# A change to a kernel

A Trainium2 kernel in raw Bass. Each change is traced through the code before it is run; then its result is given, and at the end why.

## The inputs

From the reference program:

~~~python
D_MODEL = 1024
BATCH = 1
SEQ = 512
DEPTH = 1
HEAD_DIM = 64
NSA_HEADS = 8
NSA_KV_GROUPS = 2
NSA_HPG = NSA_HEADS // NSA_KV_GROUPS
CMP_BLOCK = 32
CMP_STRIDE = 16
CMP_HIDDEN = 256
SEL_BLOCK = 64
SEL_TOPK = 16
NSA_WINDOW = 512
Q_BLOCK = 128
FORCE_SCORE = 1e6
DIL_GROUPS = ((128, 1), (512, 4), (2048, 16))
DIL_HPG = 4
DIL_HEADS = DIL_HPG * len(DIL_GROUPS)
DIL_BLOCK = 128
D_FF = -(-8 * D_MODEL // (3 * 256)) * 256
NSA_Q = NSA_HEADS * HEAD_DIM
NSA_KV = 3 * 2 * NSA_KV_GROUPS * HEAD_DIM
NSA_GATE = NSA_HEADS * 3
DIL_QKV = 3 * DIL_HEADS * HEAD_DIM
MERGE_GATE = 2 * D_MODEL
IN_SPLITS = tuple(int(c) for c in np.cumsum([NSA_Q, NSA_KV, NSA_GATE, DIL_QKV]))
D_IN = NSA_Q + NSA_KV + NSA_GATE + DIL_QKV + MERGE_GATE
NSA_OUT = NSA_HEADS * HEAD_DIM
DIL_OUT = DIL_HPG * HEAD_DIM
N_ALIBI = NSA_HEADS + DIL_HEADS
EPS = 1e-6
NEG_INF = -1e30
TINY = 1e-30
kernel_name = "hybrid_nsa_dilated_alibi_trunk"
_drawn_inputs = setup_inputs
def setup_inputs(seed: int = 0) -> dict:
    key = jax.random.key(seed)
    ks = jax.random.split(key, 16)
    def nrm(k, shape, fan):
        return jax.random.normal(k, shape, jnp.float32) * (fan ** -0.5)
    def gain(k, shape):
        return 1.0 + 0.01 * jax.random.normal(k, shape, jnp.float32)
    return {
        "x": jax.random.normal(ks[0], (BATCH, SEQ, D_MODEL), jnp.float32),
        "norm_mix": gain(ks[1], (DEPTH, D_MODEL)),
        "w_in": nrm(ks[2], (DEPTH, D_MODEL, D_IN), D_MODEL),
        "pe_k": 0.1 * jax.random.normal(ks[3], (DEPTH, CMP_BLOCK, HEAD_DIM), jnp.float32),
        "pe_v": 0.1 * jax.random.normal(ks[4], (DEPTH, CMP_BLOCK, HEAD_DIM), jnp.float32),
        "w_ck1": nrm(ks[5], (DEPTH, CMP_BLOCK * HEAD_DIM, CMP_HIDDEN), CMP_BLOCK * HEAD_DIM),
        "w_ck2": nrm(ks[6], (DEPTH, CMP_HIDDEN, HEAD_DIM), CMP_HIDDEN),
        "w_cv1": nrm(ks[7], (DEPTH, CMP_BLOCK * HEAD_DIM, CMP_HIDDEN), CMP_BLOCK * HEAD_DIM),
        "w_cv2": nrm(ks[8], (DEPTH, CMP_HIDDEN, HEAD_DIM), CMP_HIDDEN),
        "w_up_nsa": nrm(ks[9], (DEPTH, NSA_OUT, D_MODEL), NSA_OUT),
        "w_up_dil": nrm(ks[10], (DEPTH, DIL_OUT, D_MODEL), DIL_OUT),
        "w_out": nrm(ks[11], (DEPTH, D_MODEL, D_MODEL), D_MODEL),
        "norm_ffn": gain(ks[12], (DEPTH, D_MODEL)),
        "w_ffn_in": nrm(ks[13], (DEPTH, D_MODEL, 2 * D_FF), D_MODEL),
        "w_ffn_out": nrm(ks[14], (DEPTH, D_FF, D_MODEL), D_FF),
        "norm_final": gain(ks[15], (D_MODEL,)),
    }
def setup_inputs(seed=0):
    import zlib
    import numpy as np
    out = dict(_drawn_inputs(seed))
    spreads = {}
    factors = {'norm_mix': 8.0, 'pe_k': 8.0, 'pe_v': 10.514, 'norm_ffn': 33.077, 'norm_final': 32.717}
    for name, (base, spread) in spreads.items():
        noise = np.random.default_rng([zlib.crc32(name.encode()), seed]).standard_normal(out[name].shape)
        drawn = base * np.exp(spread * noise) if base else spread * noise
        out[name] = __import__('jax').numpy.asarray(drawn.astype(out[name].dtype))
    for name, factor in factors.items():
        out[name] = (out[name] * factor).astype(out[name].dtype)
    return out
~~~

## The kernel

This version passes the check below. Parts that the changes do not touch are left out, as marked.

~~~python
from contextlib import ExitStack
import concourse.bass as bass
from concourse import mybir
F32 = mybir.dt.float32
F32R = mybir.dt.float32r
I32 = mybir.dt.int32
ALU = mybir.AluOpType
ACT = mybir.ActivationFunctionType
AX = mybir.AxisListType
P = 128
D = 1024
S = 512
KC = D // P
TT = S // P
HD = 64
NH = 8
NG = 3
# ... lines 18 to 26 stand in the diff
PARTS_ORDER = (0, 2, 1, 6, 3, 7, 4, 8, 5, 9, 10)
SUMS_ORDER = (2, 3, 4, 5, 6, 7)
BY_POOL = 2
A_BESIDE = {0: (("sums", 2),), 1: (("parts", 6),), 2: (("parts", 3), ("sums", 3)), 3: (("parts", 7),),
            4: (("parts", 4), ("sums", 4)), 5: (("parts", 8),), 6: (("parts", 5), ("sums", 5)), 7: (("parts", 9),),
# ... lines 32 to 42 left out
QSCALE = HD ** -0.5
# ... lines 44 to 48 left out
VA_N = 280
U_CMP, U_QB, U_KB, U_VB, U_QA, U_KA, U_VA, U_GM, U_UP, U_WO, U_IN = 0, 1, 4, 7, 10, 12, 13, 14, 22, 26, 30
SLOT = KC * VA_N
TILES = [(u, a) for u in range(U_UP) for a in range(4 if u in (7, 8, 9, 13) else 2)]
FIRST_TILE = {u: TILES.index((u, 0)) for u in range(U_UP)}
# ... lines 54 to 69 left out
def schedule():
# ... lines 71 to 106 left out
    halves = []
# ... lines 108 to 117 left out
    halves = [(n, 4 * h) for n in tile for h in range(2)]
# ... lines 119 to 173 left out
def trunk(nc, x, norm_mix, w_in, pe_k, pe_v, w_ck1, w_ck2, w_cv1, w_cv2, w_up_nsa, w_up_dil,
          w_out, norm_ffn, w_ffn_in, w_ffn_out, norm_final, out, scratch):
    with ExitStack() as ctx:
        def sem(name):
            return ctx.enter_context(nc.semaphore(name))
        def at(name, shape, offset, dt=F32):
            return nc.alloc_sbuf_tensor_at(name, [P, *shape], dt, offset=offset)
        A = BASE
# ... lines 182 to 184 left out
        C = B + 6 * 4 * SLOT
        Dd = C + 16384
        G = Dd + 36864
        H = G + 4 * 4400
# ... lines 189 to 232 left out
        cvec = at("cvec", [48], G + 15360)
# ... lines 234 to 243 left out
        rrow = at("rrow", [S], H + 12288)
# ... lines 245 to 253 left out
        hhi, hlo = (at(f"h_{k}", [KC, S], Dd + o, F32R) for k, o in (("hi", 0), ("lo", 16384)))
# ... lines 255 to 283 left out
        gs = at("gate_scaled", [2, S], H + 4096)
# ... lines 285 to 292 left out
        thi = at("t_hi", [4, 4, 256], C, F32R)
        tlo = at("t_lo", [4, 4, 256], A + 45056, F32R)
        t7 = at("t_sums", [4, 4, 256], A + 45056)
# ... lines 296 to 299 left out
        ps = [twin[i // 2][:, i % 2, :] for i in range(8)]
# ... lines 301 to 307 left out
        hi_done, lo_done, w_used = sem("hi_done"), sem("lo_done"), sem("w_used")
# ... lines 309 to 314 left out
        r_ready, r_spread, rrow_ready, ones_ready = (
            sem(k) for k in ("r_ready", "r_spread", "rrow_ready", "ones_ready"))
# ... lines 317 to 331 left out
            sem(k) for k in ("cs_ready", "cs_added", "cs_sub", "cs_exp", "cp_ready", "ct_ready", "pct_ready"))
        cbias_ready, vc_zeroed, vc_ready = (sem(k) for k in ("cbias_ready", "vc_zeroed", "vc_ready"))
        gate_tanh, gate_ready = sem("gate_tanh"), sem("gate_ready")
        s_ready, s_max, s_exp, p_ready, t_ready, t_evac, o_ready, y_evac = (
# ... lines 336 to 342 stand in the diff
        ab_ready, m_sum, m_hi, m_lo = (sem(k) for k in ("ab_ready", "m_sum", "m_hi", "m_lo"))
        wo_ready, x2_sum, x2_ss, h_turned, h_hi, h_lo = (
            sem(k) for k in ("wo_ready", "x2_sum", "x2_ss", "h_turned", "h_hi", "h_lo"))
        gu_ready, g_scaled, gu_tanh, gt_mul, gu_free = (
            sem(k) for k in ("gu_ready", "g_scaled", "gu_tanh", "gt_mul", "gu_free"))
# ... lines 348 to 357 left out
        def split_part(u):
            first = 16 if u == U_IN else 0
            return slice(first, first + unit_parts(u)[1])
        def unit_used(u):
# ... lines 362 to 367 left out
            if u < U_IN - 1:
# ... lines 369 to 372 left out
        def a_sums_of(eng, p, done, count):
            dst = a_added[p]
            eng.wait_ge(gu_free, 2 * p + 4)
            eng.tensor_tensor(dst[:, 0], a_quarter(p, 1, 0), a_quarter(p, 1, 1), ALU.add).then_inc(done, 1)
            eng.tensor_tensor(dst[:, 1], a_quarter(p, 1, 0), a_quarter(p, 0, 0), ALU.subtract).then_inc(done, 1)
            eng.wait_ge(done, count + 2)
            eng.tensor_tensor(dst[:, 2], dst[:, 1], a_quarter(p, 1, 1), ALU.add).then_inc(done, 1)
            eng.wait_ge(done, count + 3)
            eng.tensor_tensor(dst[:, 3], a_quarter(p, 0, 1), dst[:, 2], ALU.subtract).then_inc(done, 1)
# ... lines 382 to 409 left out
        def _(sp_):
            w_in_v = w_in[0].rearrange("(k p) n -> p k n", p=P)
            def load(u):
                if u >= 2:
                    sp_.wait_ge(lo_done, u - 1)
                full = raw_full[u % 2]
                if u < U_UP:
                    dst = slot_view(raw, u, KC, VA_N if u == U_VA else 256)
# ... lines 418 to 424 left out
                    else:
                        c = C_KC if u == U_CMP else C_QB + 256 * (u - U_QB) if u < U_QA else C_GM + 256 * (u - U_GM)
                        for k in (0, 4):
                            sp_.dma_start(dst[:, k:k + 4, :], w_in_v[:, k:k + 4, c:c + 256]).then_inc(full, 16)
                        return
                    for a, b, c in cuts:
                        sp_.dma_start(dst[:, :, a:b], w_in_v[:, :, c:c + b - a]).then_inc(full, 16)
                elif u < U_WO:
                    cols = slice(256 * (u - U_UP), 256 * (u - U_UP) + 256)
                    dst = slot_view(raw, u, 6, 256)
                    for t in range(2):
                        src = w_up_nsa[0, 256 * t:256 * t + 256, cols].rearrange("(j d) n -> d j n", d=HD)
                        sp_.dma_start(dst[HD * t:HD * t + HD, 0:4, :], src).then_inc(full, 16)
                    src = w_up_dil[0, :, cols].rearrange("(t p) n -> p t n", p=P)
                    sp_.dma_start(dst[:, 4:6, :], src).then_inc(full, 16)
                else:
                    dst = slot_view(raw, u, 2, D)
                    for k in range(2):
                        r = 256 * (u - U_WO) + P * k
                        sp_.dma_start(dst[:, k, :], w_out[0, r:r + P, :]).then_inc(full, 16)
# ... lines 445 to 498 left out
            def load_in(s, j, count):
                sp_.wait_ge(lo_done, count)
                dst = slot_view(raw, s, KC, 256)
# ... lines 502 to 508 left out
            sp_.dma_start(x2_rows, x2[:]).then_inc(x2_out, 16)
# ... lines 510 to 512 left out
            def load_out(n):
                if n < 2:
                    sp_.wait_ge(lo_done, U_IN + FT - 1 + n)
# ... lines 516 to 521 left out
            for n in range(OUT_N):
                load_out(n)
                if n == 12:
                    sp_.wait_ge(x2_out, 16)
# ... lines 526 to 540 left out
        def _(pool):
            steps = [0]
            def link(ins):
                steps[0] += 1
                ins.then_inc(pool_step, 1)
                pool.wait_ge(pool_step, steps[0])
# ... lines 547 to 559 left out
            pool.wait_ge(n_turned, KC)
# ... lines 561 to 574 left out
            for r in range(4):
                rows = slice(CMP * r, CMP * r + CMP)
                pool.tensor_copy(vcst[rows, r, :, :], vc[rows, :, :]).then_inc(vc_ready, 1)
            for f in range(KC):
# ... lines 579 to 602 stand in the diff
                    pool.wait_ge(*multiplied(u - 2))
                pool.tensor_tensor(s7[s][:, 0], w[:, 0:4, P:256], w[:, 4:8, P:256], ALU.add).then_inc(s_sums, 1)
                pool.wait_ge(s_sums, 4 * k + 1)
                pool.tensor_tensor(s7[s][:, 1], s7[s][:, 0], w[:, 0:4, 0:P], ALU.subtract).then_inc(s_sums, 1)
                if u - 2 in SEVEN:
                    pool.wait_ge(m_done, 7 * sevens(u - 2) + 6)
                pool.tensor_tensor(s7[s][:, 2], w[:, 0:4, 0:P], w[:, 0:4, P:256], ALU.subtract).then_inc(s_sums, 1)
                pool.wait_ge(*multiplied(u - 2))
                pool.wait_ge(s_sums, 4 * k + 2)
                pool.tensor_tensor(s7[s][:, 3], w[:, 4:8, 0:P], s7[s][:, 1], ALU.subtract).then_inc(s_sums, 1)
            pool.wait_ge(m_done, 7 * sevens(FT - 2) + 7)
            a_sums_of(pool, 2, s_sums, 4 * N7)
            pool.wait_ge(m_done, 7 * len(SEVEN) - 1)
            a_sums_of(pool, 3, s_sums, 4 * N7 + 4)
            pool.memset(zeros[1].bitcast(F32), 0.0).then_inc(zeros_ready, 1)
            pool.wait_ge(parts_lo, PARTS_ORDER.index(8) + 1)
            pool.memset(zeros[0].bitcast(F32), 0.0).then_inc(zeros_ready, 1)
        @block.scalar
        def _(act):
# ... lines 622 to 632 left out
            def first_split_hi(q):
                part = slice(512 * q, 512 * q + 512)
                act.wait_ge(first_raw[q], 16)
                act.copy(whi[0][:, part], raw[0][:, part]).then_inc(hi_done if q == 3 else first_hi, 1)
            def second_split_hi(h):
                part = slice(1024 * h, 1024 * h + 1024)
# ... lines 639 to 647 left out
            def turned_hi(k):
                act.wait_ge(n_turned, k + 1)
                act.activation(nhi[:, k, :], ps[k % 4][:], ACT.Copy, scale=cvec[:, k:k + 1]).then_inc(n_hi, 1)
# ... lines 651 to 670 left out
            def tile(n):
# ... lines 672 to 679 left out
                elif by_act(n):
# ... lines 681 to 683 left out
                    if u == U_VA:
                        act.activation(gate[:, a, :], b[:, 256:VA_N], ACT.Tanh, scale=rhalf[:, 0, a:a + 1]).then_inc(gate_tanh, 1)
                        if a == 0:
                            act.wait_ge(v_rows_out[1], 16)
                    dst = va[:, a, :] if u == U_VA else vb[:, 0, a, :] if u == U_VB else vnat[u - U_VB - 1][:, a, :]
                    act.activation(dst, b[:, 0:256], ACT.Copy, scale=st[:, 3, a:a + 1]).then_inc(tile_evac_act, 1)
            def gate_of_merge(n):
                act.wait_ge(tile_evac_dve, evac_count(n))
                f = 2 * (TILES[n][0] - U_GM) + TILES[n][1]
                act.activation(gm[:, f, :], gm[:, f, :], ACT.Tanh, scale=0.5).then_inc(gm_tanh, 1)
            def cmp_hidden():
                act.wait_ge(h_ready, 1)
                act.activation(th[:], ps[2][:, 0:CH], ACT.Tanh, scale=0.5).then_inc(h_tanh, 1)
# ... lines 697 to 786 left out
            for f in range(KC):
# ... lines 788 to 791 left out
            for u in range(U_WO + 1, U_IN + 1):
                split_hi(u)
            def square_x2(t):
                act.wait_ge(x2_sum, 2 * t + 2)
# ... lines 796 to 801 stand in the diff
                    for k in range(4 * half, 4 * half + 4):
# ... lines 803 to 810 stand in the diff
                if u >= 2:
                    act.wait_ge(*multiplied(u - 2))
                else:
                    act.wait_ge(gu_ready, 1)
                act.copy(whi[s][:, 0:2048], raw[s][:, 0:2048]).then_inc(hi_done, 1)
            def plain_hi(u):
                s = u % 2
                act.wait_ge(raw_full[s], raw_count(U_IN + u))
                same = [v for v in SEVEN if v < u and v % 2 == s]
                if same:
                    act.wait_ge(m_done, 7 * sevens(same[-1]) + 3)
                w = slot_view(raw, s, KC, 256)
                act.copy(ahi7[s][0][:], w[:, :, 0:P]).then_inc(wa_hi, 1)
                act.copy(ahi7[s][1][:], w[:, 4:8, P:256]).then_inc(wa_hi, 1)
            def sums_hi(u, half):
# ... lines 826 to 829 left out
                pair = slice(2 * half, 2 * half + 2)
# ... lines 831 to 835 left out
                    act.wait_ge(u2_made, k)
                    act.wait_ge(g_sums, k)
                act.copy(m1u4u3[:, 0, :], ps[4 * (u % 2) + 1][:, 0:256]).then_inc(m1_out, 1)
            def tanh_gate(u):
# ... lines 840 to 866 stand in the diff
                    if u + 1 in SEVEN:
                        plain_hi(u + 1)
                        sums_hi(u + 1, 0)
                        sums_hi(u + 1, 1)
                elif u + 1 in SEVEN:
                    plain_hi(u + 1)
                    tanh_gate(u - 1)
                    sums_hi(u + 1, 0)
                    sums_hi(u + 1, 1)
                else:
                    tanh_gate(u - 1)
                    unit_hi(u + 1)
            def w_parts_hi(n):
                act.wait_ge(out_raw[n % 2], 16 * (n // 2 + 1))
                act.wait_ge(*slot_used(n))
                first = 1 if OUT_STEPS[n][2] else 0
                act.copy(w_block(out_whi, n)[:, first:4], w_block(raw, n)[:, first:4]).then_inc(wa_hi, 1)
# ... lines 884 to 888 left out
            def a_parts_hi(p):
                act.wait_ge(gu_free, 2 * p + 4)
                if p in (0, 2):
                    act.wait_ge(m_done, 7 * sevens(FT - 2) + 3)
                elif p == 1:
                    act.wait_ge(m_done, 7 * len(SEVEN) - 2)
                else:
                    act.wait_ge(m_done, 7 * len(SEVEN))
                if p == 10:
                    act.wait_ge(parts_lo, PARTS_ORDER.index(3) + 1)
                dst = a_parts[p][0]
                if p in (2, 3, 4, 5):
                    act.copy(dst[:, 0], a_quarter(p, 0, 0))
                    act.copy(dst[:, 1:3].rearrange("p b c -> p (b c)"), actt[:, 2 * p + 1, :]).then_inc(parts_hi, 1)
# ... lines 903 to 905 left out
            def a_sums_hi(p):
# ... lines 907 to 911 left out
                if p == 2:
                    act.wait_ge(m_done, 7 * len(SEVEN) - 1)
                elif p == 6:
                    act.wait_ge(parts_lo, PARTS_ORDER.index(4) + 1)
                elif p == 7:
                    act.wait_ge(parts_lo, PARTS_ORDER.index(5) + 1)
# ... lines 918 to 977 left out
            def final_scale(t):
# ... lines 979 to 981 left out
                act.activation(xg[:, t, :], xg[:, t, :], ACT.Copy, scale=st[:, 3, t:t + 1]).then_inc(fin_ready, 1)
# ... lines 983 to 995 left out
            act.activation(xg[:, 3, 0:512], xg[:, 3, 0:512], ACT.Copy, scale=st[:, 3, 3:4]).then_inc(fin_ready, 1)
# ... lines 997 to 999 left out
        def _(dve):
            steps = [0]
            def link(ins):
                steps[0] += 1
                ins.then_inc(dve_step, 1)
                dve.wait_ge(dve_step, steps[0])
            def split_lo(u):
                dve.wait_ge(hi_done, u + 1)
                n = unit_parts(u)[1]
                dve.tensor_tensor(wlo[u % 2][:, split_part(u)], raw[u % 2][:, 0:n], whi[u % 2][:, split_part(u)].bitcast(F32),
                                  ALU.subtract).then_inc(lo_done, 1)
# ... lines 1011 to 1023 left out
            def spread_r(norm, bank):
                dve.wait_ge(r_spread, norm + 1)
                dve.tensor_copy(rrow[:], ps[bank][:]).then_inc(rrow_ready, 1)
                dve.wait_ge(rrow_ready, norm + 1)
            dve.memset(ones[:], 1.0).then_inc(ones_ready, 1)
            dve.wait_ge(rows_turned, 1)
            dve.tensor_copy(cvec[:, 0:16], ps[4][:, 0:16]).then_inc(cvec_ready, 1)
            dve.wait_ge(cvec_ready, 1)
            def first_split_lo(q):
# ... lines 1033 to 1037 left out
                dve.tensor_tensor(wlo[0][:, part], raw[0][:, part], whi[0][:, part].bitcast(F32),
                                  ALU.subtract).then_inc(lo_done if q == 3 else first_lo, 1)
            def second_split_lo(h):
# ... lines 1041 to 1046 left out
                ins.then_inc(lo_done if h else second_lo, 1)
            def turned_x_lo(k):
                dve.wait_ge(n_hi, k + 1)
                dve.scalar_tensor_tensor(out=nlo[:, k, :], in0=ps[k % 4][:], scalar=cvec[:, k:k + 1],
                                         in1=nhi[:, k, :].bitcast(F32), op0=ALU.mult, op1=ALU.subtract).then_inc(n_lo, 1)
# ... lines 1052 to 1066 left out
            dve.tensor_copy(cvec[:, 16:48], ps[6][:, 0:32]).then_inc(codes_ready, 1)
# ... lines 1068 to 1121 left out
            def tile(n):
# ... lines 1123 to 1125 left out
                if u == U_CMP:
# ... lines 1127 to 1129 left out
                    dst = ctmp[:, a, :].rearrange("p (s q c) -> p c q s", s=2, q=8)
# ... lines 1131 to 1135 left out
                elif not by_act(n):
                    dve.wait_ge(tile_ready, n - 1)
                    src, row = ps[TILE_BANK[n]][:], rrow[:]
                    if u < U_VB:
                        g = (u - U_QB) % 3
                        dst = (qb if u < U_KB else kb)[:, 2 * g + a, :]
                        if g:
                            dst = dst.rearrange("p (r t) -> p r t", r=4)
                            src, row = (v.rearrange("p (t r) -> p r t", r=4) for v in (src, row))
                    elif u < U_KA:
                        dst = qa[:, 2 * (u - U_QA) + a, :]
                    elif u == U_KA:
                        if a == 0:
                            dve.wait_ge(v_rows_out[0], 16)
                        dst = ka[:, a, :]
                    else:
                        dst = gm[:, 2 * (u - U_GM) + a, :]
                    scale = QSCALE if u < U_KB or U_QA <= u < U_KA else 1.0
# ... lines 1154 to 1243 left out
            def cmp_scores():
                dve.wait_ge(cs_ready, 1)
                dve.wait_ge(cbias_ready, 1)
                for i in range(TT):
                    dst, bias = (v[:, i].rearrange("p (g j) n -> p j g n", g=2) for v in (sc, cbias))
# ... lines 1249 to 1255 left out
                dve.tensor_tensor(s3, s3, cst[:, 0].unsqueeze(2).to_broadcast([P, 32, CMP]),
                                  ALU.subtract).then_inc(cs_sub, 1)
# ... lines 1258 to 1283 left out
            def scale(n):
# ... lines 1285 to 1308 left out
            def y_split_lo(part):
                for k in ((0, 1), (2,))[part]:
                    a, b, src = ((4, 6, yb[:]), (0, 3, ya[:, 0:3, :]), (3, 4, ya[:, 3:4, :]))[k]
                    dve.wait_ge(y_hi, k + 1)
                    dve.tensor_tensor(ylo[:, a:b, :], src, yhi[:, a:b, :].bitcast(F32), ALU.subtract).then_inc(y_lo, 1)
            for job, n in SCHEDULE:
# ... lines 1315 to 1336 left out
                elif job == "parts_of_k":
                    dve.wait_ge(k_hi, 1)
                    dve.tensor_tensor(khl[:, 1], ka[:], khl[:, 0].bitcast(F32), ALU.subtract).then_inc(k_lo, 1)
                elif job == "parts_of_q":
                    dve.wait_ge(q_hi, n + 1)
                    dve.tensor_tensor(qhl[n % 2][:, 1], qa[:, n], qhl[n % 2][:, 0].bitcast(F32), ALU.subtract).then_inc(q_lo, 1)
# ... lines 1343 to 1357 left out
            for f in range(KC):
# ... lines 1359 to 1361 left out
                if f == 0:
                    dve.wait_ge(gm_tanh, 2 * KC)
                if f >= 2:
                    dve.wait_ge(m_hi, f - 1)
                    dve.wait_ge(m_lo, f - 1)
# ... lines 1367 to 1375 left out
            dve.sem_inc(gu_free, 2)
# ... lines 1377 to 1393 left out
            def unit_lo(u):
                s = u % 2
                dve.wait_ge(hi_done, U_IN + u + 1)
                dve.tensor_tensor(wlo[s][:, 0:2048], raw[s][:, 0:2048], whi[s][:, 0:2048].bitcast(F32),
                                  ALU.subtract).then_inc(lo_done, 1)
            def plain_lo(u):
# ... lines 1400 to 1402 left out
                dve.tensor_tensor(alo7[s][0][:], w[:, :, 0:P], ahi7[s][0][:].bitcast(F32), ALU.subtract).then_inc(wa_lo, 1)
                dve.wait_ge(wa_hi, 2 * k + 2)
                dve.tensor_tensor(alo7[s][1][:], w[:, 4:8, P:256], ahi7[s][1][:].bitcast(F32), ALU.subtract).then_inc(wa_lo, 1)
            def sums_lo(u, half):
                s, pair = u % 2, slice(2 * half, 2 * half + 2)
                if half:
                    dve.wait_ge(hi_done, U_IN + u + 1)
                else:
                    dve.wait_ge(s_hi, sevens(u) + 1)
                dve.tensor_tensor(slo7[s][:, pair], s7[s][:, pair], shi7[s][:, pair].bitcast(F32),
                                  ALU.subtract).then_inc(lo_done if half else s_lo, 1)
            def halves(v):
                return v.rearrange("p (b c) -> p b c", b=2)
            def up_sum(u):
                return halves(twin[2 * (u % 2) + 1].rearrange("p b c -> p (b c)")[:, 256:768])
# ... lines 1418 to 1422 left out
            def u4u3_sums(u):
# ... lines 1424 to 1428 left out
                dve.tensor_tensor(m1u4u3[:, 1:3, :], halves(ps[a + 3][:]),
                                  u2s[:].unsqueeze(1).to_broadcast([P, 2, 256]), ALU.add).then_inc(u4u3_made, 1)
            def scaled_gate(u):
                s = u % 2
                if u in SEVEN:
                    k = sevens(u)
                    dve.wait_ge(u4u3_made, k + 1)
                    dve.wait_ge(m_done, 7 * k + 7)
                    gate = halves(ps[4 * s][:])
                    dve.tensor_tensor(gate, gate, m1u4u3[:, 0:2, :], ALU.add).then_inc(g_sums, 1)
                    dve.wait_ge(g_sums, k + 1)
                    dve.tensor_tensor(gs[:, s, :], ps[4 * s][:], rrow[:], ALU.mult).then_inc(g_scaled, 1)
                    dve.tensor_tensor(up_sum(u), up_sum(u), m1u4u3[:, 2:3, :].to_broadcast([P, 2, 256]),
# ... lines 1442 to 1456 stand in the diff
            unit_lo(2)
# ... lines 1458 to 1501 stand in the diff
                if OUT_STEPS[n][2]:
                    w, added, k = w_block(raw, n), w_added[n % 2], out_sevens(n)
                    dve.wait_ge(out_raw[n % 2], 16 * (n // 2 + 1))
                    dve.wait_ge(*slot_used(n))
                    dve.tensor_tensor(added[:, 0:2], w[:, 0:1].to_broadcast([P, 2, 256]), w[:, 1:3],
                                      ALU.subtract).then_inc(w_sums, 1)
                    dve.wait_ge(w_sums, 3 * k + 1)
                    dve.tensor_tensor(added[:, 2], w[:, 1], added[:, 1], ALU.subtract).then_inc(w_sums, 1)
                    dve.wait_ge(w_sums, 3 * k + 2)
                    dve.tensor_tensor(added[:, 3], w[:, 3], added[:, 2], ALU.subtract).then_inc(w_sums, 1)
                first = 1 if OUT_STEPS[n][2] else 0
                dve.wait_ge(wa_hi, 2 * N7 + n + 1)
                dve.tensor_tensor(w_block(wlo, n)[:, first:4], w_block(raw, n)[:, first:4],
                                  w_block(out_whi, n)[:, first:4].bitcast(F32), ALU.subtract).then_inc(wa_lo, 1)
                if OUT_STEPS[n][2]:
                    dve.wait_ge(s_hi, N7 + k + 1)
                    sums = [r[n % 2][:, 1024:2048].rearrange("p (b c) -> p b c", b=4) for r in (out_whi, wlo)]
                    dve.tensor_tensor(sums[1], added[:], sums[0].bitcast(F32), ALU.subtract).then_inc(s_lo, 1)
            def a_parts_lo(p):
                dve.wait_ge(parts_hi, PARTS_ORDER.index(p) + 1)
                hi, lo = a_parts[p]
                if p in (2, 3, 4, 5):
                    dve.tensor_tensor(lo[:, 0], a_quarter(p, 0, 0), hi[:, 0].bitcast(F32), ALU.subtract)
                    dve.tensor_tensor(lo[:, 1:3].rearrange("p b c -> p (b c)"), actt[:, 2 * p + 1, :],
                                      hi[:, 1:3].rearrange("p b c -> p (b c)").bitcast(F32),
                                      ALU.subtract).then_inc(parts_lo, 1)
                else:
                    dve.tensor_tensor(lo[:].rearrange("p b c -> p (b c)"),
                                      actt[:, 2 * p:2 * p + 2, :].rearrange("p k n -> p (k n)"),
                                      hi[:].rearrange("p b c -> p (b c)").bitcast(F32), ALU.subtract).then_inc(parts_lo, 1)
            def a_sums_lo(p):
                k = SUMS_ORDER.index(p)
                dve.wait_ge(sums_hi_done, k + 1)
                hi, lo = a_sums[p]
                dve.tensor_tensor(lo[:], a_added[p][:], hi[:].bitcast(F32), ALU.subtract).then_inc(sums_lo_done, 1)
# ... lines 1537 to 1568 left out
            dve.wait_ge(m_done, 7 * sevens(FT - 2) + 7)
# ... lines 1570 to 1573 left out
            dve.wait_ge(m_done, 7 * len(SEVEN) - 2)
# ... lines 1575 to 1639 left out
            def gained(t, first, cols=slice(0, 512)):
                dve.wait_ge(x3_sum, X3_BASED + first)
# ... lines 1642 to 1665 left out
        def _(pe):
            def split_product(dst, w, x_, start, stop):
                pe.matmul(dst, w[0], x_[0], start=start, stop=False)
                pe.matmul(dst, w[0], x_[1], start=False, stop=False)
                return pe.matmul(dst, w[1], x_[0], start=False, stop=stop)
# ... lines 1671 to 1691 left out
            def compression_tiles():
                for k in range(KC):
# ... lines 1694 to 1701 left out
                    if k == 6:
                        pe.wait_ge(lo_done, 1)
# ... lines 1704 to 1719 left out
            def tile(n, steps=range(KC)):
                u, a = TILES[n]
                bank = TILE_BANK[n]
                if steps[0] == 0:
                    if a == 0:
# ... lines 1725 to 1727 left out
                        else:
                            pe.wait_ge(lo_done, u + 1)
# ... lines 1730 to 1939 left out
            for f in range(KC):
# ... lines 1941 to 1943 left out
                if f % 2 == 0:
                    pe.wait_ge(hi_done, u + 1)
                    pe.wait_ge(lo_done, u + 1)
# ... lines 1947 to 1949 left out
                for k, (lo, hi) in ((1, (4, 6)), (0, (0, 4))):
                    if f == 0 and k:
                        pe.wait_ge(y_lo, 2)
                    for c in range(lo, hi):
                        if f == 0 and c == 3:
                            pe.wait_ge(y_lo, 3)
                        ins = split_product(ps[2 * (f % 2) + k][:], [v[:, c, P * (f % 2):P * (f % 2) + P] for v in w],
                                            (yhi[:, c, :], ylo[:, c, :]), c == lo, c == hi - 1)
                ins.then_inc(ab_ready, 1)
            def to_tokens(act_pairs, w_pairs, tiles, first, last, done, between=None, halves=(0, 1), ended=()):
                for t in tiles:
                    for half in halves:
                        for k in range(2):
                            ins = split_product(
                                ps[2 * t + half][:], [v[:, k, P * t:P * t + P] for v in act_pairs],
                                [v[:, k, 512 * half:512 * half + 512] for v in w_pairs],
                                first and k == 0, (last or (t, half) in ended) and k == 1)
                        if last:
                            ins.then_inc(done, 1)
                    if between and t:
                        between(t - 1)
                return ins
            def w_out_unit(c, tiles, between=None):
                return to_tokens([v[:, 2 * c:2 * c + 2, :] for v in (mhi, mlo)],
                                 [slot_view(r, U_WO + c, 2, D) for r in (whi, wlo)], tiles, c == 0, c == 3,
                                 wo_ready, between)
# ... lines 1976 to 1979 left out
            for c in range(4):
                pe.wait_ge(m_hi, 2 * c + 2)
                pe.wait_ge(m_lo, 2 * c + 2)
                pe.wait_ge(hi_done, U_WO + c + 1)
                pe.wait_ge(lo_done, U_WO + c + 1)
                if c == 0:
                    w_out_unit(c, (2, 3))
                    pe.wait_ge(m_sum, KC)
                ins = w_out_unit(c, range(2 if c == 0 else TT), turn_x2 if c == 3 else None)
                if c < 3:
                    ins.then_inc(w_used, 1)
            pe.sem_inc(gu_ready, 1)
# ... lines 1992 to 1999 stand in the diff
                            w = [r[0][:, split_part(U_IN)].rearrange("p (k n) -> p k n", k=KC)[:, k, P * half:P * half + P]
                                 for r in (whi, wlo)]
                            ins = split_product(ps[half][:, tokens], w, (hhi[:, k, tokens], hlo[:, k, tokens]),
                                                k == 0, k == KC - 1)
                        if ready == TT and half == 0:
                            turn_x2(TT - 1)
                ins.then_inc(gu_ready, 1)
            def plain_unit(u, between=None):
# ... lines 2008 to 2019 stand in the diff
                k, s = sevens(u), u % 2
                a = 4 * s
                early, late = slice(0, 256), slice(256, 512)
                def product(bank, c, w, x_):
                    for j in range(4):
                        ins = split_product(ps[bank][:, c:c + 256], [v[:, j, :] for v in w], [v[:, j, :] for v in x_],
# ... lines 2026 to 2031 left out
                def turned(lo, tokens):
                    return [v[:, lo:lo + 4, tokens] for v in (hhi, hlo)]
                def mixed(b):
                    return [v[:, T_AT[b]] for v in (thi, tlo)]
# ... lines 2036 to 2049 stand in the diff
                product(a, 256, summed(3), turned(4, late))
            ffn_first()
            plain_unit(1, lambda: spread_r(1, 2))
            for u in range(2, FT):
                if u in SEVEN:
# ... lines 2055 to 2057 left out
            def a_block(p, i, k):
                return [v[:, QUARTERS[p].index((i, k))] for v in a_parts[p]]
# ... lines 2060 to 2067 left out
            def then_zeros(n, at_w):
                first = hi_at[n % 2] + at_w
                return span[:, first:2 * zeros_at[1] - first].rearrange("p (b c) -> p b c", b=2)[:, :, 0:256]
# ... lines 2071 to 2073 left out
            def out_product(places, act_pair, w_pair, opening, last):
                for t, (bank, cols) in enumerate(places):
                    act_t, dst = [v[:, P * t:P * t + P] for v in act_pair], ps[bank][:, cols]
                    if opening is not None and (t == 0 or bank != places[0][0]):
                        opened(bank, act_t[0], opening)
                    else:
                        pe.matmul(dst, act_t[0], w_pair[0], start=False, stop=False)
                    pe.matmul(dst, act_t[0], w_pair[1], start=False, stop=False)
                    ins = pe.matmul(dst, act_t[1], w_pair[0], start=False, stop=last and t == 1)
                return ins
            def out_ready(n):
                half, p, seven = OUT_STEPS[n]
                pe.wait_ge(wa_lo, 2 * N7 + n + 1)
                pe.wait_ge(parts_lo, PARTS_ORDER.index(p) + 1)
                if seven:
                    pe.wait_ge(sums_lo_done, SUMS_ORDER.index(p) + 1)
# ... lines 2090 to 2158 left out
            pe.wait_ge(gu_free, 23)
            for n in range(OUT_N - 2):
                if n == 2:
                    pe.wait_ge(gu_free, 24)
# ... lines 2163 to 2208 left out
~~~

## The check

Each version is built for the chip and then run in the instruction-level simulator with its race detector on. The run must end, and the outputs must be finite and agree with the reference within bounds. A version can fail by a data race, a semaphore race, a deadlock, NaN or inf, wrong values, a read of memory that it has not written, or a refusal by the build. The simulator fills memory that was never written with NaN and refuses most reads of bytes that still belong to an earlier tile. The race detector takes semaphore waits and drains, with what follows from them, as order. Queue order serves between TensorE's matmuls and transposes, except in the row-tile case below; on another engine it does not order a compute instruction's write after an earlier compute instruction's read, whatever the distance. It also counts as data races, when nothing orders them, two engines on one PSUM bank and 32-partition quadrant, reads included; two matmuls from different row tiles of one tiling mode into one bank and quadrant; and two Pool instructions in which different Q7 cores both read or both write the same 16 partitions, the cores being counted from each operand's start partition. A wait on an engine's compute instruction covers its earlier compute instructions. Most reads of SBUF or PSUM bytes last written under another tensor's name are refused, padding included.

## Change 1, to the kernel above

~~~diff
--- before.py
+++ after.py
@@ -18,9 +18,14 @@
 DIL = (1, 4, 16)
 FF = 2816
 FT = FF // P
-SEVEN = tuple(range(5, 22))
+SEVEN = tuple(range(3, 22))
 N7 = len(SEVEN)
 T_AT = (1, 2, 3, 0)
+QUARTER_AT = ((T_AT[1], T_AT[0]), (T_AT[3], T_AT[2]))
+MADE_ORDER = (2, 0, 1, 3)
+LOW_ORDER = (3, 1, 0, 2)
+PLAIN_BANK = (0, 4, 2)
+NT = 0
 OUT_STEPS = tuple((0, p, p in (2, 3, 4, 5)) for p in (0, 1, 2, 6, 3, 7, 4, 8, 5, 9, 10)) + tuple(
     (1, p, p in (2, 3, 4, 5, 6, 7)) for p in (2, 3, 4, 5, 6, 7, 8, 9, 10, 0, 1))
 OUT_N = len(OUT_STEPS)
@@ -336,7 +341,7 @@
             sem(k) for k in ("s_ready", "s_max", "s_exp", "p_ready", "t_ready", "t_evac", "o_ready", "y_evac"))
         k_hi, k_lo, q_hi, q_lo = (sem(k) for k in ("k_hi", "k_lo", "q_hi", "q_lo"))
         y_hi, y_lo = sem("y_hi"), sem("y_lo")
-        t_made, t1_made, t_hi, t_lo, x2_out = (sem(k) for k in ("t_made", "t1_made", "t_hi", "t_lo", "x2_out"))
+        h_copied, t_made, t_hi, t_lo, x2_out = (sem(k) for k in ("h_copied", "t_made", "t_hi", "t_lo", "x2_out"))
         wa_hi, wa_lo, s_sums, m_done, s_hi, s_lo, m1_out, u2_made, u4u3_made, g_sums, up_sums = (
             sem(k) for k in ("wa_hi", "wa_lo", "s_sums", "m_done", "s_hi", "s_lo", "m1_out", "u2_made", "u4u3_made",
                              "g_sums", "up_sums"))
@@ -579,24 +584,12 @@
                 pool.wait_ge(m_hi, f + 1)
                 pool.tensor_tensor(mlo[:, f, :], mt[:, f % 2, 2, :], mhi[:, f, :].bitcast(F32),
                                    ALU.subtract).then_inc(m_lo, 1)
-            pool.wait_ge(h_lo, 2 * TT)
-            pool.wait_ge(lo_done, U_IN + 3)
-            h_f, l_f = hhi[:].bitcast(F32), hlo[:].bitcast(F32)
-            first, second = slice(0, 4), slice(4, 8)
-            early, late = slice(0, 256), slice(256, 512)
-            link(pool.tensor_tensor(t7[:, T_AT[2]], h_f[:, second, late], h_f[:, first, late], ALU.subtract))
-            link(pool.tensor_tensor(t7[:, T_AT[2]], t7[:, T_AT[2]], l_f[:, second, late], ALU.add))
-            pool.tensor_tensor(t7[:, T_AT[2]], t7[:, T_AT[2]], l_f[:, first, late], ALU.subtract).then_inc(t_made, 1)
-            pool.wait_ge(t_made, 1)
-            link(pool.tensor_tensor(t7[:, T_AT[1]], t7[:, T_AT[2]], h_f[:, first, early], ALU.add))
-            pool.tensor_tensor(t7[:, T_AT[1]], t7[:, T_AT[1]], l_f[:, first, early], ALU.add).then_inc(t_made, 1)
-            pool.wait_ge(t_made, 2)
-            link(pool.tensor_tensor(t7[:, T_AT[3]], h_f[:, second, early], t7[:, T_AT[1]], ALU.subtract))
-            pool.tensor_tensor(t7[:, T_AT[3]], t7[:, T_AT[3]], l_f[:, second, early], ALU.add).then_inc(t_made, 1)
             for u in SEVEN:
                 k, s = sevens(u), u % 2
                 w = slot_view(raw, s, KC, 256)
                 pool.wait_ge(raw_full[s], raw_count(U_IN + u))
+                if k == 0:
+                    pool.wait_ge(m_lo, KC)
                 if u - 2 in SEVEN:
                     pool.wait_ge(m_done, 7 * sevens(u - 2) + 5)
                 else:
@@ -796,6 +789,13 @@
                 if t:
                     act.wait_ge(x2_ss, t)
                 act.activation(sq[:], x2[:, t, :], ACT.Square, accum_out=st[:, 1, t:t + 1]).then_inc(x2_ss, 1)
+            def copy_h(t, half):
+                act.wait_ge(h_lo, 2 * t + half + 1)
+                dst = t7[:, QUARTER_AT[half][t // 2], :, P * (t % 2):P * (t % 2) + P]
+                for k in range(4):
+                    ins = act.activation(dst[:, k, :], ps[2 * t + half][:, P * k:P * k + P], ACT.Copy,
+                                         scale=cvec[:, 8 + 4 * half + k:9 + 4 * half + k])
+                ins.then_inc(h_copied, 1)
             for t in range(TT):
                 for half in range(2):
                     act.wait_ge(h_turned, 2 * t + half + 1)
@@ -803,8 +803,11 @@
                         ins = act.activation(hhi[:, k, P * t:P * t + P], ps[2 * t + half][:, P * (k % 4):P * (k % 4) + P],
                                              ACT.Copy, scale=cvec[:, 8 + k:9 + k])
                     ins.then_inc(h_hi, 1)
-                if 1 <= t < 3:
-                    square_x2(t - 1)
+                if t == 1:
+                    copy_h(0, 0)
+                    copy_h(0, 1)
+                elif t == 2:
+                    copy_h(1, 0)
             def unit_hi(u):
                 s = u % 2
                 act.wait_ge(raw_full[s], raw_count(U_IN + u))
@@ -840,27 +843,28 @@
                 s = u % 2
                 act.wait_ge(g_scaled, u + 1)
                 act.activation(tm[:, 0, :], gs[:, s, :], ACT.Silu).then_inc(gu_tanh, 1)
-            def part_of_t(n, b):
-                if b:
-                    act.wait_ge(t_made, n + 1)
-                else:
-                    act.wait_ge(t1_made, 3)
+            def mixed_hi(b):
+                act.wait_ge(t_made, MADE_ORDER.index(b) + 1)
                 act.copy(thi[:, T_AT[b]], t7[:, T_AT[b]]).then_inc(t_hi, 1)
+            copy_h(1, 1)
+            copy_h(2, 0)
+            copy_h(2, 1)
             unit_hi(1)
+            copy_h(3, 0)
+            copy_h(3, 1)
+            square_x2(0)
+            square_x2(1)
             square_x2(2)
             square_x2(3)
             unit_hi(2)
+            act.wait_ge(x2_out, 16)
+            act.wait_ge(x2_ss, TT)
+            mixed_hi(2)
+            mixed_hi(0)
+            mixed_hi(1)
+            mixed_hi(3)
             tanh_gate(0)
-            tanh_gate(1)
-            unit_hi(3)
-            act.wait_ge(x2_out, 16)
-            part_of_t(0, 2)
-            part_of_t(1, 1)
-            tanh_gate(2)
-            unit_hi(4)
-            part_of_t(2, 3)
-            part_of_t(3, 0)
-            for u in range(4, FT):
+            for u in range(2, FT):
                 if u in SEVEN:
                     keep_m1(u)
                     tanh_gate(u - 1)
@@ -1442,15 +1446,30 @@
                                       ALU.add).then_inc(up_sums, 1)
                 else:
                     dve.wait_ge(gu_ready, plains(u) + 2)
-                    dve.tensor_tensor(gs[:, s, :], ps[4 * s][:], rrow[:], ALU.mult).then_inc(g_scaled, 1)
+                    dve.tensor_tensor(gs[:, s, :], ps[PLAIN_BANK[u]][:], rrow[:], ALU.mult).then_inc(g_scaled, 1)
             def gated(u):
                 s = u % 2
                 dve.wait_ge(gu_tanh, u + 3)
                 if u in SEVEN:
                     dve.wait_ge(up_sums, sevens(u) + 1)
-                up = up_sum(u) if u in SEVEN else halves(ps[4 * s + 1][:])
+                up = up_sum(u) if u in SEVEN else halves(ps[PLAIN_BANK[u] + 1][:])
                 dve.tensor_tensor(halves(actt[:, u, :]), up, halves(tm[:, 0, :]), ALU.mult).then_inc(gu_free, 1)
+            def mixed(b):
+                if b == 2:
+                    dve.wait_ge(h_copied, 2 * TT)
+                a0, a1, op = ((T_AT[0], T_AT[1], ALU.subtract), (T_AT[2], T_AT[1], ALU.add),
+                              (T_AT[2], T_AT[0], ALU.subtract), (T_AT[3], T_AT[1], ALU.subtract))[b]
+                dve.tensor_tensor(t7[:, T_AT[b]], t7[:, a0], t7[:, a1], op).then_inc(t_made, 1)
+                dve.wait_ge(t_made, MADE_ORDER.index(b) + 1)
+            def mixed_lo(b):
+                at_b = T_AT[b]
+                dve.wait_ge(t_hi, NT + MADE_ORDER.index(b) + 1)
+                dve.tensor_tensor(tlo[:, at_b], t7[:, at_b], thi[:, at_b].bitcast(F32), ALU.subtract).then_inc(t_lo, 1)
             unit_lo(1)
+            mixed(2)
+            mixed(0)
+            mixed(1)
+            mixed(3)
             dve.wait_ge(x2_ss, TT)
             rsqrt(st[:, 1, 0:4], st[:, 1, 4:8], st[:, 3, 0:4], st[:, 3, 4:8], (r_ready, 2))
             link(dve.tensor_scalar(rhalf[:, 1, :], st[:, 3, 0:4], 1.0, None, ALU.mult))
@@ -1458,44 +1477,21 @@
             spread_r(1, 2)
             scaled_gate(0)
             gated(0)
-            scaled_gate(1)
-            gated(1)
-            unit_lo(3)
-            t1 = t7[:, T_AT[0]]
-            dve.tensor_tensor(t1, hhi[:, 0:4, 256:512].bitcast(F32), hhi[:, 0:4, 0:256].bitcast(F32),
-                              ALU.subtract).then_inc(t1_made, 1)
-            dve.wait_ge(t1_made, 1)
-            dve.tensor_tensor(t1, t1, hlo[:, 0:4, 256:512].bitcast(F32), ALU.add).then_inc(t1_made, 1)
-            dve.wait_ge(t1_made, 2)
-            dve.tensor_tensor(t1, t1, hlo[:, 0:4, 0:256].bitcast(F32), ALU.subtract).then_inc(t1_made, 1)
-            scaled_gate(2)
-            gated(2)
-            unit_lo(4)
-            dve.wait_ge(t_made, 3)
-            t_order = (2, 1, 3, 0)
-            def part_of_t_lo(n):
-                b = t_order[n]
-                dve.wait_ge(t_hi, n + 1)
-                at_b = T_AT[b]
-                dve.tensor_tensor(tlo[:, at_b], t7[:, at_b], thi[:, at_b].bitcast(F32), ALU.subtract).then_inc(t_lo, 1)
-            part_of_t_lo(0)
-            part_of_t_lo(1)
-            for u in range(4, FT):
+            for u in range(2, FT):
+                if u == 2:
+                    mixed_lo(LOW_ORDER[0])
                 scaled_gate(u - 1)
-                if u == 4:
-                    part_of_t_lo(2)
                 gated(u - 1)
                 if u + 1 in SEVEN:
                     plain_lo(u + 1)
-                    if u == 4:
-                        part_of_t_lo(3)
+                if u == 2:
+                    for b in LOW_ORDER[1:]:
+                        mixed_lo(b)
                 if u in SEVEN and u < FT - 1:
                     u2_sum(u)
                 if u + 1 in SEVEN:
                     sums_lo(u + 1, 0)
                     sums_lo(u + 1, 1)
-                elif u + 1 < FT:
-                    unit_lo(u + 1)
                 if u < FT - 1 and u in SEVEN:
                     u4u3_sums(u)
             def w_parts_lo(n):
@@ -1992,8 +1988,11 @@
             def ffn_first():
                 pe.wait_ge(hi_done, U_IN + 1)
                 pe.wait_ge(lo_done, U_IN + 1)
+                pe.wait_ge(h_copied, 1)
                 for tokens, ready in ((slice(0, 256), TT), (slice(256, S), 2 * TT)):
                     for half in range(2):
+                        if half:
+                            pe.wait_ge(h_copied, 2)
                         for k in range(KC):
                             if half == 0 and k % 4 == 0:
                                 pe.wait_ge(h_lo, ready if k or ready == TT else ready - 1)
@@ -2008,12 +2007,15 @@
                 s = u % 2
                 pe.wait_ge(hi_done, U_IN + u + 1)
                 pe.wait_ge(lo_done, U_IN + u + 1)
-                pe.wait_ge(gu_free, u + 1)
+                if u == 1:
+                    pe.wait_ge(h_copied, 6)
+                else:
+                    pe.wait_ge(rrow_ready, 2)
                 for half in range(2):
                     for k in range(KC):
                         w = [slot_view(r, s, KC, 256)[:, k, P * half:P * half + P] for r in (whi, wlo)]
-                        ins = split_product(ps[4 * s + half][:], w, (hhi[:, k, :], hlo[:, k, :]), k == 0, k == KC - 1)
-                        if between and half == 0 and k == 4:
+                        ins = split_product(ps[PLAIN_BANK[u] + half][:], w, (hhi[:, k, :], hlo[:, k, :]), k == 0, k == KC - 1)
+                        if between and half == 1 and k == 0:
                             between()
                 ins.then_inc(gu_ready, 1)
             def seven_unit(u):
@@ -2036,14 +2038,16 @@
                 pe.wait_ge(wa_lo, 2 * k + 2)
                 pe.wait_ge(gu_free, u + 1)
                 product(a + 1, 0, plain(0, 4), turned(0, early))
-                pe.wait_ge(t_lo, 3)
+                pe.wait_ge(t_lo, NT + 1)
                 product(a + 2, 256, [v[s][1][:] for v in (ahi7, alo7)], mixed(3))
                 product(a, 0, plain(4, 8), turned(4, early))
                 pe.wait_ge(s_lo, k + 1)
-                pe.wait_ge(t_lo, 4)
+                pe.wait_ge(t_lo, NT + 2)
                 pe.wait_ge(m1_out, k + 1)
                 product(a + 1, 256, summed(1), mixed(1))
+                pe.wait_ge(t_lo, NT + 3)
                 product(a + 3, 0, summed(0), mixed(0))
+                pe.wait_ge(t_lo, NT + 4)
                 pe.wait_ge(hi_done, U_IN + u + 1)
                 pe.wait_ge(lo_done, U_IN + u + 1)
                 product(a + 3, 256, summed(2), mixed(2))
~~~

### Trace

1. Hunks in order.
- Constants: `SEVEN` starts at 3, so `N7` = 19; `QUARTER_AT` = ((2,1),(0,3)), `MADE_ORDER`, `LOW_ORDER`, `PLAIN_BANK` = (0,4,2), `NT` = 0.
- Semaphores: `t1_made` goes, `h_copied` comes.
- Pool: the `t7` block goes, with its waits on `h_lo`, `lo_done` and `t_made`; `m_lo >= KC` is added at k = 0.
- ScalarE: `copy_h` writes `t7` from `ps[2t+half]`; copies are interleaved, the squares move later; `mixed_hi` replaces `part_of_t`; the loop starts at u = 2.
- VectorE: plain units read `PLAIN_BANK`; `mixed` and `mixed_lo` work on `t7`, `tlo`; the loop starts at 2.
- TensorE: `h_copied` waits in `ffn_first`; `plain_unit` loses its `gu_free` wait and changes banks; `t_lo` waits become 1 to 4.

2. Values in `t7`. Name the quarters: A = first/early in slot 2, B = first/late in slot 1, C = second/early in slot 0, D = second/late in slot 3. `mixed(2)`: slot 3 = D − B, the old T2. `mixed(0)`: slot 1 = B − A, the old T0. `mixed(1)`: slot 2 = T2 + A, the old T1. `mixed(3)`: slot 0 = C − T1, the old T3. `mixed(0)` overwrites B after `t_made >= 1`, and `mixed(1)` overwrites A after `t_made >= 2`. The scale column `8 + 4*half + k` equals the one used for `hhi`. The algebra is unchanged.

3. `h_copied` order: (0,0)=1, (0,1)=2, (1,0)=3, (1,1)=4, (2,0)=5, (2,1)=6, (3,0)=7, (3,1)=8. Each copy reads its bank after `h_lo >= 2t+half+1`, so VectorE has left that bank. `ffn_first` writes bank 0 after count 1 and bank 1 after count 2. `plain_unit(1)` writes banks 4 and 5 after count 6. All match.

4. Banks 2 and 3. `spread_r(1, 2)` on TensorE runs inside `plain_unit(1)`, behind `h_copied >= 6`, which covers counts 3 and 4. `plain_unit(2)` writes banks 2 and 3 after `rrow_ready >= 2`, the end of VectorE's read of bank 2. `scaled_gate(2)` waits `gu_ready >= plains(2)+2`. Closed.

5. `seven_unit(3)`: s = 1, a = 4, banks 4 to 7, wait `gu_free >= 4`. With the two increments of `dve.sem_inc(gu_free, 2)`, 4 is `gated(1)`, the last reader of banks 4 and 5; banks 6 and 7 were released by count 8, which VectorE waited for in `mixed(2)`. `seven_unit(4)` takes banks 0 to 3 after `gu_free >= 5`, which is `gated(2)`, the reader of bank 3 following the reader of bank 2. Both hold.

6. Does `copy_h` write `t7` too early? `t7` sits at `A + 45056`. The old first writes waited on `h_lo >= 8` and `lo_done >= U_IN + 3`; the new first write follows only `h_lo >= 1` and `h_turned >= 4`. Which other tensors share `A + 45056` onward is in lines left out (189 to 283). `wlo` and `whi` are still in use at that time, but their offsets are not printed. No printed line shows an overlap with a tensor in use at that time, so no fault is established here; it stays the largest open risk.

7. `thi` lies at `C`. `mixed_hi` writes it after `x2_out >= 16` and the new `x2_ss >= TT`, which is a wait on ScalarE's own squares, so their reads of `x2` and writes of `sq` are complete. Covered.

8. `tlo` and `t7` share bytes under two names. `mixed_lo(b)` reads `t7` slot and writes `tlo` slot after ScalarE's copy. `t_hi` counts: b=2→1, 0→2, 1→3, 3→4. `mixed_lo(3)` waits 4 and comes first, so all ScalarE reads of `t7` are done. Each slot is read as `t7` once more, by the instruction that rewrites it. VectorE's own earlier reads are covered by `t_made >= 4`. `t_lo` counts: 3→1, 1→2, 0→3, 2→4, matching TensorE's `mixed(3)`, `mixed(1)`, `mixed(0)`, `mixed(2)`.

9. Deadlock, early stretch. `copy_h(0,0)` needs `h_lo >= 1`, which needs `h_hi >= 1`, already issued. `ffn_first` holds `turn_x2(3)` after tokens 0:256, half 0, needing `h_copied >= 1` and `h_lo >= 4`; both come from ScalarE work at t ≤ 1. ScalarE at t = 3 waits `h_turned >= 7` after `copy_h(1,0)`, which needs `h_lo >= 3` only. `copy_h(2,1)` needs `h_lo >= 6`. No cycle.

10. Deadlock, middle stretch. `unit_hi(1)` waits `gu_ready >= 1` (the `sem_inc`). `unit_hi(2)` waits `multiplied(0)`, the end of `ffn_first`, independent of later ScalarE work. VectorE: `unit_lo(1)`, `mixed` (count 8), `x2_ss >= 4`, rsqrt, `unit_lo(2)`, `spread_r`. TensorE's spread needs `r_ready`, produced before `unit_lo(2)`. `x2_out`: the store precedes `load_out` on SP; its position against `load_in` is in left-out lines, and ScalarE's wait moved from after `unit_hi(3)` to after `unit_hi(2)`. If the store were issued after a load waiting on `lo_done` of unit 2 or lower, VectorE still reaches it: `unit_lo(2)` needs only `unit_hi(2)`. `gated(0)` needs `tanh_gate(0)`, after the four `mixed_hi`, all satisfiable.

11. Loop u = 2. ScalarE: 2 is not in `SEVEN`, 3 is: `plain_hi(3)`, `tanh_gate(1)`, `sums_hi(3, ·)`. `plain_hi(3)` has `same` empty, so it waits only on `raw_full[1]`. That load follows `lo_done` of unit 1, not TensorE's use of unit 1. In the passing version `plain_hi(5)` stood in the same position against unit 3, so by that structure `ahi7[1]` must be apart from `whi[1]`; this alone does not close it. ScalarE has waited before it for, among others, `multiplied(0)`, `m_lo` through `wo_ready` and `h_turned`, `x2_out`, `x2_ss >= TT`, `g_scaled >= 1`. The placement of `ahi7` is left out. `hhi`, `hlo` stay live; `m`-phase buffers are dead by `h_turned`.

12. VectorE at u = 2: `mixed_lo(3)`, `scaled_gate(1)` (bank 4, `gu_ready >= 3`), `gated(1)` waiting `gu_tanh >= 4` from `tanh_gate(1)`, which follows `plain_hi(3)`; that needs load 3, which needs `lo_done` of unit 1, already given. `sums_lo(3,1)` increments `lo_done` as unit 3, keeping the count after `unit_lo(2)`; `hi_done` likewise runs 1, 2, then `sums_hi(3,1)`. The removed `elif` branch is unreachable, since u+1 ≥ 3 is in `SEVEN` up to 21.

13. Pool at u = 3: waits `raw_full[1]`, `m_lo >= 8` (its own reads of `mt`, `mhi` complete), `multiplied(1)`. That last wait follows `h_copied >= 6` and `ffn_first`, which waited `h_lo >= 7` and 8, replacing the dropped `h_lo` wait. It no longer follows `lo_done >= U_IN + 3`; `s7` placement is left out. Later counts use `N7` and `len(SEVEN)` and scale.

14. `tm[:, 0]` and `gs`: `tanh_gate(1)` waits `g_scaled >= 2`, issued by VectorE after `gated(0)`, so it covers that read of `tm`. `scaled_gate(2)` rewrites `gs[:, 0]` after `gated(1)` waited `gu_tanh >= 4`. `square_x2` chains on `x2_ss`. ScalarE reading PSUM into SBUF with a pointer scale is legal.

15. Every printed bank, count and value closes. The riskiest new access is `copy_h` writing `t7` early; on the PSUM side `act.wait_ge(h_lo, 2 * t + half + 1)` and the `h_copied` waits close it, and its SBUF side rests on unprinted offsets. The forecast is a pass, with a data race on an aliased buffer as the main alternative.

Verdict before the run: it passes the check (chance of passing: 62 in 100).

### Result

The version passed the check. It also gave the right result on a Trainium2 chip.

## Why change 1 passed

A near version failed with a data race:

~~~text
PsumBankConflict: PSUM bank conflict (core 0): DVE READ(bank0) and the earlier Activation READ(bank0) both use PSUM bank 0, partitions 0-31, and nothing orders them: the earlier instruction is Activation instruction #290 and engine DVE is only synchronized with Activation instructions through #282.
Prior Instruction I-1299 : ACT Activation out=[dt.float32@t_sums_201_set+2816:[[4096, 128], [1, 128]]] in=[dt.float32@bank0_set+384:[[1024, 128], [1, 128]], 0, dt.float32@cvec_105_set+11:[[48, 128], [1, 1]], 0] func=ActivationFunctionType.Copy  update:S[h_copied]++1
[cut]
~~~

From that version to this one (the hunks that bear on the fault; 8 others are left out):

~~~diff
--- before.py
+++ after.py
@@ -789,11 +790,11 @@
                     act.wait_ge(x2_ss, t)
                 act.activation(sq[:], x2[:, t, :], ACT.Square, accum_out=st[:, 1, t:t + 1]).then_inc(x2_ss, 1)
-            def copy_h(t):
-                for half in range(2):
-                    dst = t7[:, QUARTER_AT[half][t // 2], :, P * (t % 2):P * (t % 2) + P]
-                    for k in range(4):
-                        ins = act.activation(dst[:, k, :], ps[2 * t + half][:, P * k:P * k + P], ACT.Copy,
-                                             scale=cvec[:, 8 + 4 * half + k:9 + 4 * half + k])
-                    ins.then_inc(h_copied, 1)
+            def copy_h(t, half):
+                act.wait_ge(h_lo, 2 * t + half + 1)
+                dst = t7[:, QUARTER_AT[half][t // 2], :, P * (t % 2):P * (t % 2) + P]
+                for k in range(4):
+                    ins = act.activation(dst[:, k, :], ps[2 * t + half][:, P * k:P * k + P], ACT.Copy,
+                                         scale=cvec[:, 8 + 4 * half + k:9 + 4 * half + k])
+                ins.then_inc(h_copied, 1)
             for t in range(TT):
                 for half in range(2):
@@ -803,8 +804,9 @@
                                              ACT.Copy, scale=cvec[:, 8 + k:9 + k])
                     ins.then_inc(h_hi, 1)
-                if t < 2:
-                    copy_h(t)
+                if t == 1:
+                    copy_h(0, 0)
+                    copy_h(0, 1)
                 elif t == 2:
-                    square_x2(0)
+                    copy_h(1, 0)
             def unit_hi(u):
                 s = u % 2
~~~

The most fragile new access is `copy_h`: a further ScalarE read of `ps[2 * t + half]`, a bank VectorE also reads. The deciding rule is in the message and in the Trainium skill, "PSUM — Partial Sum Buffer": two engines on one bank and 32-partition quadrant collide, reads against reads included. The two agree.

The near version's `copy_h(t)` had no wait and ran at `t < 2`, right after `h_hi`. The message names its last copy for t = 0, half 0: `t_sums` offset 2816 = 2·1024 + 3·256 (slot 2, k = 3), bank 0 offset 384 = 128·3, `cvec` column 11 = 8 + 3. VectorE was synchronized only through #282, likely the instruction that raises `h_hi` to 1: four `hhi` copies and four `t7` copies later stands #290. The VectorE instruction is cut from the message; it is likely one of the reads that the `h_lo` increment covers, in left-out lines.

`act.wait_ge(h_lo, 2 * t + half + 1)` holds each copy until VectorE has finished with that bank. In the kernel before the change, ScalarE's only printed reads of the turned `x2` there, the `hhi` copies, end with the `h_hi` increment, so no printed ScalarE read of that data followed it. That wait added alone: not run.

The trace in hindsight. Step 3 decided it: it tied each copy to `h_lo >= 2t+half+1`, and step 15 named that line as closing the riskiest access. Step 3's "VectorE has left that bank" rested on the unprinted producer of `h_lo`; the near version's message supports it. Steps 6, 7, 11 and 13 rested on left-out offsets (neighbours of `t7` and `thi`, `ahi7`, `s7`); steps 10, 11 and 13 on the left-out `multiplied`, load counts and SP order. The race-free run settles those aliasing and deadlock doubts for the check; the chip run separately gave the right result.

To carry over. When a change adds a ScalarE read of a PSUM bank that VectorE also reads, find the semaphore wait that orders the two reads, bank by bank, as well as the wait that keeps the next matmul out of that bank.
